# A change to a kernel

A Trainium2 kernel in raw Bass. Each change is traced through the code before it is run; then its result is given, and at the end why.

## The inputs

From the reference program:

~~~python
D_MODEL = 1024
BATCH = 1
SEQ = 1024
DEPTH = 2
DEC_BATCH = 8
DEC_SEQ = 1
PAST_LEN = 8192
PAGE_SIZE = 128
N_EVEN = (DEPTH + 1) // 2
N_ODD = DEPTH // 2
CHUNK = 64
EPS = 1e-6
NEG = -1e30
A_HEADS = 4
A_DK = 128
A_DV = 128
CONV_W = 4
A_QK = A_HEADS * A_DK
A_V = A_HEADS * A_DV
A_CONV_CH = 2 * A_QK + A_V
B_HEADS = 4
B_DK = 128
B_DV = 128
B_QK = B_HEADS * B_DK
B_V = B_HEADS * B_DV
ROPE_BASE = 10000.0
IN_A = A_CONV_CH + 2 * A_HEADS + A_V + 2 * B_QK + 2 * B_V
MIX_A = A_V + B_V
C_HEADS = 4
C_DK = 128
C_DV = 256
C_QK = C_HEADS * C_DK
C_V = C_HEADS * C_DV
IN_C = 2 * C_QK + 2 * C_V + 2 * C_HEADS
D_FF = 4 * D_MODEL
kernel_name = 'hybrid_gdn_retention_mlstm_step'
~~~

The reference program's inputs, by name, type and shape:

~~~text
x_prompt: float32 [1, 1024, 1024]
x_sample: float32 [8, 1, 1024]
state_conv_a: float32 [1, 8, 3, 1536]
state_delta_a: float32 [1, 8, 4, 128, 128]
state_ret_b: float32 [1, 8, 4, 128, 128]
state_mlstm_C: float32 [1, 8, 4, 128, 256]
state_mlstm_n: float32 [1, 8, 4, 128]
state_mlstm_m: float32 [1, 8, 4]
norm_mix_a: float32 [1, 1024]
w_in_a: float32 [1, 1024, 4104]
w_conv_a: float32 [1, 4, 1536]
a_log: float32 [1, 4]
dt_bias: float32 [1, 4]
gdn_gain: float32 [1, 128]
ret_gain: float32 [1, 128]
w_out_a: float32 [1, 1024, 1024]
norm_mix_c: float32 [1, 1024]
w_in_c: float32 [1, 1024, 3080]
b_gate_c: float32 [1, 8]
mlstm_gain: float32 [1, 256]
w_out_c: float32 [1, 1024, 1024]
norm_ffn: float32 [2, 1024]
w_up: float32 [2, 1024, 4096]
w_down: float32 [2, 4096, 1024]
final_gain: float32 [1024]
~~~

## The kernel

This version passes the check below. Parts that the changes do not touch are left out, as marked.

~~~python
from contextlib import ExitStack, contextmanager
import numpy as np
import concourse.bass as bass
from concourse import mybir
ALU = mybir.AluOpType
ACT = mybir.ActivationFunctionType
F32 = mybir.dt.float32
F32R = mybir.dt.float32r
P = 128
D_MODEL = 1024
SEQ = 1024
NB = 8
TOK = SEQ + NB
NT = 3
TT = TOK // NT
KC = D_MODEL // P
HEADS = 4
DK = 128
C = 128
# ... lines 20 to 23 left out
GROUPS = D_FF // D_MODEL
EPS = 1e-6
PAST_LEN = 8192
ROPE_BASE = 10000.0
# ... lines 28 to 45 stand in the diff
V_CONV = 48
V_M0 = V_CONV + 48
V_N0 = V_M0 + NB
V_HIST = V_N0 + HEADS * NB
V_ALL = V_HIST + 12 * 3 * NB
# ... lines 51 to 54 left out
class Tally:
    def __init__(self, eng, step):
        self.eng, self.step = eng, step
        self.n, self.names, self.last = {}, {}, None
        self.i, self.per = None, {}
# ... lines 60 to 64 left out
    def made(self, sem):
        key = sem.name
        self.n[key] = self.n.get(key, 0) + 1
        self.last = (sem, key)
        self.at = self._value(key)
        return sem, 1
    def stepped(self):
        return self.made(self.step)
    def settle(self):
        self.eng.wait_ge(self.last[0], self.at)
    def awaited(self, sem, by=1):
        key = "w " + sem.name
        self.n[key] = self.n.get(key, 0) + by
        return sem, self._value(key)
# ... lines 79 to 91 left out
def build(nc, io):
    with ExitStack() as ctx:
        def sem(name):
            return ctx.enter_context(nc.semaphore(name))
        base = (nc.sbuf_base + 31) // 32 * 32
        cursor = [base]
        def place(name, shape, dtype=F32, at=None):
            size = int(np.prod(shape[1:])) * 4
            if at is None:
                at = cursor[0]
                cursor[0] += (size + 31) // 32 * 32
            return nc.alloc_sbuf_tensor_at(name, list(shape), dtype, offset=at)
        R = TOK * 4
        raw = [place(f"w_raw{s}", [P, KC, P]) for s in range(2)]
        w_hi = [place(f"w_hi{s}", [P, KC, P], F32R) for s in range(2)]
        w_lo = [place(f"w_lo{s}", [P, KC, P], F32R) for s in range(2)]
        region = []
        ops = []
# ... lines 110 to 113 left out
        H = place("h", [P, KC, TOK])
        MIX = place("mix", [P, KC, TOK], at=h_at)
        extra = cursor[0]
        SSQ = place("ssq", [P, TOK])
        SQT = place("sq_third", [P, TOK])
        consts = place("consts", [P, K_ALL])
        vec = place("vec", [P, V_ALL])
# ... lines 121 to 123 left out
        convo = place("conv_out_rows", [P, 12, 3 + 3 * NB])
# ... lines 125 to 135 left out
        T_third = place("mlp_t", [P, TT], at=extra)
        U_third = place("mlp_u", [P, TT], at=extra + TT * 4)
        slots = []
        for layer in range(2):
# ... lines 140 to 145 stand in the diff
        rows_c = place("gate_rows_c", [P, TOK], at=h_at + 7 * R)
        ident, ones, causal = (consts[:, k:k + P] for k in (K_ID, K_ONE, K_CAUS))
        PJ = ctx.enter_context(nc.psum_tensor("proj", [P, NT, 512], F32))
        MB = [ctx.enter_context(nc.psum_tensor(f"bank{b}", [P, 512], F32)) for b in range(5)]
        w_loaded = [sem("w_loaded0"), sem("w_loaded1")]
# ... lines 151 to 156 stand in the diff
        state_in, state_final, stored = sem("state_in"), sem("state_final"), sem("stored")
        dve_step, act_step = sem("dve_step"), sem("act_step")
        setup_done = sem("setup_done")
        to_act, to_dve, to_pe = sem("to_act"), sem("to_dve"), sem("to_pe")
        act_to_pe = sem("act_to_pe")
        y_done = sem("y_done")
        full = {r: [sem(f"full_{r}{b}") for b in range(5)] for r in ("dve", "act")}
        drained = {r: [sem(f"drained_{r}{b}") for b in range(5)] for r in ("dve", "act")}
        def third(a, tt):
            return a[:, tt * TT:(tt + 1) * TT]
# ... lines 167 to 174 left out
        XR = {"mix0": 24, "xg1": 48, "hid0": 72, "xg2": 168, "mix1": 192, "xg3": 216, "hid1": 240}
        block = ctx.enter_context(nc.Block())
        @block.sync
        def _(sp):
# ... lines 179 to 185 left out
        def _(pool):
            def split(s, loads, done, free):
# ... lines 188 to 192 left out
                nc.gpsimd.tensor_tensor(w_lo[s][:], raw[s][:], w_hi[s][:].bitcast(F32),
                                        ALU.subtract).then_inc(w_split, 1)
# ... lines 195 to 201 left out
        def _(pe):
            n = Tally(pe, None)
            owner = [None] * 5
            def claim(b, reader):
                if owner[b]:
                    pe.wait_ge(drained[owner[b]][b], n.n["f" + owner[b] + str(b)])
                owner[b] = reader
            def publish(ins, b):
# ... lines 210 to 233 stand in the diff
                pe.wait_ge(ssq_added, 21 * (number + 1))
                for tt in range(NT):
                    claim(tt, "act")
                    publish(nc.tensor.matmul(MB[tt][:, 0:TT], ones, third(SSQ, tt), start=True, stop=True), tt)
            def over_partitions(lhs, src, reader):
# ... lines 239 to 241 left out
            def per_chunk(b, reader, half, f):
                claim(b, reader)
                for q in range(4):
                    last = f(MB[b][:, q * C:(q + 1) * C], 4 * half + q)
# ... lines 246 to 252 left out
            def sample_outer(values):
# ... lines 254 to 256 left out
                for j, v in enumerate(values):
                    last = nc.tensor.transpose(MB[4][0:NB, (j + 1) * P:(j + 2) * P], v, ident)
                publish(last, 4)
            def mixer_ab(s, h, delta):
# ... lines 261 to 341 left out
            def mixer_c(s, h):
# ... lines 343 to 363 left out
                for c in range(NC_):
# ... lines 365 to 374 left out
                    last = mm(MB[2][:, c:c + 1], chunk(QKW, c), ones[:, 0:1], False, True)
# ... lines 376 to 378 left out
                    for j, v in enumerate((chunk(V0, c), chunk(V1, c), ones[:, 0:1])):
                        last = mm(MB[3][:, j * P:j * P + v.shape[1]], chunk(Kd, c), v)
# ... lines 381 to 397 left out
                for j in range(2):
                    yield "outer"
                    pe.wait_ge(*n.awaited(to_pe))
                    for half in range(2):
                        claim(half, "dve")
                        publish(mm(MB[half][:], krow[0:NB, :], s[11][0:NB, half * 512:(half + 1) * 512]), half)
                yield "output"
                pe.wait_ge(*n.awaited(act_to_pe))
                for tt in range(NT):
# ... lines 407 to 416 stand in the diff
                for k in range(KC):
                    tile(t0 + 16 * g + k, (t0 + k) % 2, X)
                for k in range(KC):
                    tile(t0 + 16 * g + 8 + k, (t0 + k) % 2, Y, hid + 24 * g if k == 0 else None)
            def rows_turned(rows, count):
                pe.wait_ge(*n.awaited(to_pe))
                for half in range(2):
                    claim(half, "dve")
                    for q in range(4):
                        last = nc.tensor.transpose(MB[half][:, q * count:(q + 1) * count],
# ... lines 427 to 429 left out
            def projections(t0, count, X):
                for t in range(t0, t0 + count):
                    yield from tile_steps(t, t % 2, X)
            def weave(mixer, following, fill):
                for place in mixer:
                    for _ in range(fill[place]):
                        next(following, None)
                for _ in following:
                    pass
            XA, XB = ops
            pe.wait_ge(setup_done, 1)
            pe.wait_ge(consts_in, 32)
            tile(0, 0, XA, 0, first=True)
            norm_finish(0)
            for _ in projections(T_AB, 4, XA):
                pass
# ... lines 446 to 469 stand in the diff
            n = Tally(v, dve_step)
            tt_, ts_, stt = nc.vector.tensor_tensor, nc.vector.tensor_scalar, nc.vector.scalar_tensor_tensor
            def take(b):
                v.wait_ge(*n.awaited(full["dve"][b]))
                return MB[b]
            def done(b):
                return n.made(drained["dve"][b])
            def step(ins):
                ins.then_inc(*n.stepped())
                n.settle()
            def tell(sem):
                n.settle()
                v.sem_inc(*n.made(sem))
            def drain(t, tt, f):
                v.wait_ge(proj_full, 3 * t + tt + 1)
# ... lines 485 to 500 stand in the diff
            def project_steps(t, dst, scale=None):
                def f(ps, tt):
                    if scale is None:
                        return tt_(third(dst, tt), ps, third(rbc, tt), ALU.mult)
                    return stt(third(dst, tt), ps, scale, third(rbc, tt), ALU.mult, ALU.mult)
                for tt in range(NT):
                    drain(t, tt, f)
                    yield
            def projections(s, t0, u, count):
# ... lines 510 to 535 stand in the diff
                        step(nc.vector.tensor_copy(hi, m))
                        tt_(lo, m, hi.bitcast(F32), ALU.subtract).then_inc(x_ready, 1)
            def sample_outer(vm, j, pairs):
                step(tt_(cut(vm[0:NB, 0:NB * P], NB), rep(vrow[0:NB, j * P:(j + 1) * P], NB),
                         spread(consts[0:NB, K_ID:K_ID + NB], P), ALU.mult))
            def mixer_ab(s, h, delta, unit):
                def gate():
                    v.wait_ge(*n.awaited(to_dve))
                    step(stt(MIX[:, unit, :], s[16][:], 1.0, s[3][:], ALU.add, ALU.mult))
                def conv(x):
                    blk = x * HEADS + h
                    src, dst = s[x], s[4 + x]
# ... lines 548 to 561 left out
                if delta:
# ... lines 563 to 568 left out
                    for c in range(NC_):
                        last = ts_(chunk(s[11], c), chunk(s[7], c), gcol[:, c, h:h + 1], 0.0, ALU.subtract, ALU.min)
# ... lines 571 to 729 left out
            def mixer_c(s, h):
# ... lines 731 to 829 left out
                for half in range(2):
                    ps = take(2 + half)
                    for x in (12, 14):
                        o = chunk(s[x], 4 * half, 4)
                        last = tt_(o, o, ps[:], ALU.mult)
# ... lines 835 to 843 left out
            def mlp(t0, X, Y, number, gain, Xn):
                def up(t, c):
                    for tt in range(NT):
                        drain(t, tt, lambda ps, tt: tt_(T_third[:], ps, third(rbc, tt), ALU.mult))
                        v.wait_ge(proj_drained, 3 * t + tt + 1)
                        step(stt(U_third[:], T_third[:], 0.0, T_third[:], ALU.max, ALU.mult))
                        hi, lo = (y[:, c, tt * TT:(tt + 1) * TT] for y in Y)
                        step(nc.vector.tensor_copy(hi, U_third[:]))
                        tt_(lo, U_third[:], hi.bitcast(F32), ALU.subtract).then_inc(x_ready, 1)
                v.wait_ge(*n.awaited(rbc_ready))
                with n.loop(GROUPS - 1, {dve_step.name: 2 * NT * KC}) as g:
                    for c in range(KC):
                        up(t0 + 16 * g + c, c)
                    for c in range(KC):
                        for tt in range(NT):
                            hh = H[:, c, tt * TT:(tt + 1) * TT]
                            drain(t0 + 16 * g + 8 + c, tt, lambda ps, tt: tt_(hh, hh, ps, ALU.add))
                t1 = t0 + 16 * (GROUPS - 1)
                for c in range(KC):
# ... lines 863 to 869 stand in the diff
            v.wait_ge(consts_in, 32)
            for a, m in ((V_CONV, 48), (V_GDN, 4)):
                last = ts_(vec[:, a:a + m], vec[:, a:a + m], 0.5, None, ALU.mult)
            last.then_inc(setup_done, 1)
# ... lines 874 to 880 stand in the diff
            for tt in range(NT):
                v.wait_ge(proj_full, tt + 1)
                step(tt_(s[12][0:HEADS, tt * TT:(tt + 1) * TT], PJ[0:HEADS, tt, 0:TT], rbc[0:HEADS, tt * TT:(tt + 1) * TT], ALU.mult))
                tt_(rows_a[32:36, tt * TT:(tt + 1) * TT], PJ[32:36, tt, 0:TT],
                    rbc[32:36, tt * TT:(tt + 1) * TT], ALU.mult).then_inc(proj_drained, 1)
            v.wait_ge(proj_drained, NT)
            first = projections(s, T_AB, 0, 4)
            a = s[12][0:HEADS, :]
            ts_(a, a, vec[0:HEADS, V_DTB:V_DTB + 1], None, ALU.add).then_inc(*n.made(to_act))
# ... lines 890 to 898 left out
            ts_(rows_a[32:36, :], rows_a[32:36, :], 0.5, 0.5, ALU.mult, ALU.add).then_inc(*n.made(to_pe))
            for _ in first:
                pass
            for half in range(2):
                ps = take(half)
                nc.vector.tensor_copy(gcol[:, 4 * half:4 * half + 4, :], cut(ps[:, 0:4 * 36], 4)).then_inc(*done(half))
            n.settle()
            tell(to_act)
            v.wait_ge(*n.awaited(to_dve))
            step(stt(negbe[:], negbe[:], -1.0, gcol[:, :, 32:36], ALU.mult, ALU.mult))
            v.wait_ge(mask_in, 32)
# ... lines 910 to 920 stand in the diff
            v.wait_ge(h_spilled, 16 * KC)
            step(nc.vector.memset(rows_c[0:100, :], 0.0))
            I, F, B, Mr = (s[j][0:HEADS, :] for j in (12, 13, 14, 15))
            for tt in range(NT):
                v.wait_ge(proj_full, 3 * T_GC + tt + 1)
                step(tt_(I[:, tt * TT:(tt + 1) * TT], PJ[0:HEADS, tt, 0:TT], rbc[0:HEADS, tt * TT:(tt + 1) * TT], ALU.mult))
                tt_(F[:, tt * TT:(tt + 1) * TT], PJ[32:36, tt, 0:TT], rbc[32:36, tt * TT:(tt + 1) * TT],
                    ALU.mult).then_inc(proj_drained, 1)
            all_drained(T_GC)
            first = projections(s, T_C, 0, 6)
            step(ts_(I, I, vec[0:HEADS, V_BI:V_BI + 1], None, ALU.add))
            ts_(F, F, vec[0:HEADS, V_BF:V_BF + 1], None, ALU.add).then_inc(*n.made(to_act))
# ... lines 933 to 951 left out
            tt_(rows_c[96:100, :], I, B, ALU.subtract).then_inc(*n.made(to_pe))
# ... lines 953 to 956 left out
            for half in range(2):
                ps = take(half)
                nc.vector.tensor_copy(gcol[:, 4 * half:4 * half + 4, HEADS:2 * HEADS], cut(ps[:, 0:400], 4)[:, :, 64:68])
                nc.vector.tensor_copy(gcol[:, 4 * half:4 * half + 4, 0:HEADS],
# ... lines 961 to 975 stand in the diff
                stt(H[:, c, :], H[:, c, :], vcol(V_GAIN["final"] + c), rbc[:], ALU.mult, ALU.mult).then_inc(y_done, 1)
        @block.scalar
        def _(a):
# ... lines 979 to 981 left out
            def take(b):
                a.wait_ge(*n.awaited(full["act"][b]))
                return MB[b]
            def done(b):
                return n.made(drained["act"][b])
            def step(ins):
                ins.then_inc(*n.stepped())
                n.settle()
            def tell(sem):
                n.settle()
                a.sem_inc(*n.made(sem))
            def rsqrt_of_banks(dst, scale, sig):
                for tt in range(NT):
                    ps = take(tt)
# ... lines 996 to 1018 stand in the diff
                        ps = take(tt)
                        act(third(s[8], tt), ps[:, 0:TT], ACT.Copy).then_inc(*done(tt))
                act(s[16][:], s[3][:], ACT.Tanh, scale=0.5).then_inc(*n.made(to_dve))
                if delta:
                    a.wait_ge(*n.awaited(to_act))
                    act(s[10][:], s[4][:], ACT.Tanh).then_inc(*n.made(to_dve))
                    a.wait_ge(*n.awaited(to_act))
                    act(s[7][:], s[7][:], ACT.Exp)
                    act(s[11][:, 0:SEQ], s[11][:, 0:SEQ], ACT.Exp).then_inc(*n.made(to_dve))
                    a.wait_ge(*n.awaited(to_act))
                    act(s[10][:], s[4][:], ACT.Square).then_inc(*n.made(act_to_pe))
                    a.wait_ge(*n.awaited(to_act))
                    act(s[12][:], s[5][:], ACT.Tanh).then_inc(*n.made(to_dve))
                    a.wait_ge(*n.awaited(to_act))
                    act(s[12][:], s[5][:], ACT.Square).then_inc(*n.made(act_to_pe))
                    a.wait_ge(*n.awaited(to_act))
                    act(s[13][:], s[6][:], ACT.Tanh).then_inc(*n.made(to_dve))
                    nc.scalar.preload_act_table_set(LNEXP)
                    for sq in (10, 12):
                        rsqrt_of_banks(s[sq], 1.0, to_dve)
                    OT = s[6]
                else:
                    for x in range(2):
                        rot = s[(12, 14)[x]]
                        act(rot[0:64, :], s[x][64:128, :], ACT.Copy)
                        act(rot[64:128, :], s[x][0:64, :], ACT.Copy).then_inc(*n.made(to_dve))
                    OT = s[11]
                for c in range(NC_):
# ... lines 1047 to 1060 stand in the diff
                last.then_inc(*n.made(to_dve))
                a.wait_ge(*n.awaited(to_act))
                act(s[11][:, 0:SEQ], s[11][:, 0:SEQ], ACT.Exp)
                for j in (8, 10):
                    act(small[:, j * NB:(j + 1) * NB], small[:, j * NB:(j + 1) * NB], ACT.Exp)
                for tt in range(NT):
                    ps = take(tt)
                    act(third(s[6], tt), ps[:, 0:TT], ACT.Exp).then_inc(*done(tt))
                n.settle()
                tell(to_dve)
                for c in range(NC_):
                    for j, x in enumerate((12, 14)):
# ... lines 1073 to 1078 stand in the diff
                store(io["p_n"][h], S[:, 2 * P:2 * P + 1])
                store(io["s_n"][h], vec[:, V_N0 + h * NB:V_N0 + (h + 1) * NB])
                a.wait_ge(*n.awaited(to_act))
                act(s[10][:], s[12][:], ACT.Square)
                act(s[11][:], s[14][:], ACT.Square).then_inc(*n.made(act_to_pe))
                nc.scalar.preload_act_table_set(LNEXP)
                rsqrt_of_banks(s[10], 1.0 / (2 * P), to_dve)
            a.dma_start(consts[:], io["consts"]).then_inc(consts_in, 16)
            a.dma_start(vec[:], io["vec"]).then_inc(consts_in, 16)
            for c in range(KC):
# ... lines 1089 to 1098 stand in the diff
            a.wait_ge(mask_in, 16)
            a.dma_start(levels[:], io["levels"].rearrange("p (l m) -> p l m", l=LEVELS)).then_inc(mask_in, 16)
            s = slots[0]
            a.wait_ge(*n.awaited(to_act))
# ... lines 1103 to 1107 left out
            act(rows_a[32:36, :], rows_a[32:36, :], ACT.Tanh, scale=0.5).then_inc(*n.made(to_dve))
            a.wait_ge(*n.awaited(to_act))
            act(negbe[:], gcol[:, :, 0:HEADS], ACT.Exp).then_inc(*n.made(to_dve))
            for u in range(2 * HEADS):
                if u == HEADS:
                    a.wait_ge(proj_drained, 3 * (T_AB + 4 * u))
# ... lines 1114 to 1127 stand in the diff
            s = slots[1]
            a.dma_start(s[11][0:HEADS, :], io["scan_mask"]).then_inc(mask_in, 16)
            a.wait_ge(*n.awaited(to_act))
# ... lines 1131 to 1133 left out
            act(t, t, ACT.Ln, bias=eps[0:HEADS, 1:2]).then_inc(*n.made(to_dve))
            a.wait_ge(*n.awaited(to_act))
            store(io["p_m"], s[15][0:HEADS, SEQ - 1:SEQ])
            store(io["s_m"], s[15][0:HEADS, SEQ:TOK])
# ... lines 1138 to 1152 stand in the diff
    i = np.arange(P)
    consts = np.zeros((P, K_ALL), f)
    consts[:, K_ID:K_ID + P] = np.eye(P)
# ... lines 1156 to 1182 left out
def kernel(x_prompt, x_sample, state_conv_a, state_delta_a, state_ret_b, state_mlstm_C, state_mlstm_n, state_mlstm_m,
# ... lines 1184 to 1187 left out
    def arr(a):
        return np.asarray(a)
    f = np.float32
    def tiles_of(w, rows, cols):
        w = arr(w)[rows:rows + D_MODEL]
        return [w[:, c:c + P].reshape(KC, P, P).transpose(1, 0, 2) for c in cols]
# ... lines 1194 to 1198 left out
    def mlp_tiles(layer):
        out = []
        for g in range(GROUPS):
# ... lines 1202 to 1219 stand in the diff
    for name, a in (("mix_a", arr(norm_mix_a)[0]), ("ffn0", arr(norm_ffn)[0]), ("mix_c", arr(norm_mix_c)[0]),
                    ("ffn1", arr(norm_ffn)[1]), ("final", arr(final_gain))):
        vec[:, V_GAIN[name]:V_GAIN[name] + KC] = a.reshape(KC, P).T
    vec[:, V_GDN] = arr(gdn_gain)[0]
# ... lines 1224 to 1245 left out
    io = {k: nc.dram_tensor(k, a.shape, F32, kind="ExternalInput").ap() for k, a in ins.items()}
    io.update({k: nc.dram_tensor(k, s, F32, kind="ExternalOutput").ap() for k, s in outs.items()})
    io["h_spill"] = nc.dram_tensor("h_spill", (KC, P, TOK), F32, kind="Internal").ap()
# ... lines 1249 to 1260 left out
    return tuple(np.ascontiguousarray(o) for o in out)
~~~

## The check

Each version is built for the chip and then run in the instruction-level simulator with its race detector on. The run must end, and the outputs must be finite and agree with the reference within bounds. A version can fail by a data race, a semaphore race, a deadlock, NaN or inf, wrong values, a read of memory that it has not written, or a refusal by the build. The simulator fills memory that was never written with NaN and refuses most reads of bytes that still belong to an earlier tile. The race detector takes semaphore waits and drains, with what follows from them, as order. Queue order serves between TensorE's matmuls and transposes, except in the row-tile case below; on another engine it does not order a compute instruction's write after an earlier compute instruction's read, whatever the distance. It also counts as data races, when nothing orders them, two engines on one PSUM bank and 32-partition quadrant, reads included; two matmuls from different row tiles of one tiling mode into one bank and quadrant; and two Pool instructions in which different Q7 cores both read or both write the same 16 partitions, the cores being counted from each operand's start partition. A wait on an engine's compute instruction covers its earlier compute instructions. Most reads of SBUF or PSUM bytes last written under another tensor's name are refused, padding included.

## Change 1, to the kernel above

~~~diff
--- before.py
+++ after.py
@@ -28,18 +28,24 @@
 QSCALE = DK ** -0.5
 T_AB = 1
 T_OUTA = T_AB + 2 * HEADS * 4
-T_MLP0 = T_OUTA + KC
+T_MLP0 = T_OUTA + KC + 1
 T_GC = T_MLP0 + GROUPS * 2 * KC
 T_C = T_GC + 1
 T_OUTC = T_C + HEADS * 6
-T_MLP1 = T_OUTC + KC
+T_MLP1 = T_OUTC + KC + 1
 TILES = T_MLP1 + GROUPS * 2 * KC
+KTAIL = (1, 2)
+PARTIAL = ((3, 0, 1, 2), (4, 5, 2, 3))
+ORDER = ((3, 4, 0, 5, 1, 6, 2, 7), (4, 0, 5, 6, 2, 1, 3, 7))
+IN_TURN = tuple(range(KC))
 DELTA_FILL = {"conv q": 20, "conv k": 16, "conv v": 14, "norm": 2, "operands": 8, "level": 0, "scan": 1,
               "state": 1, "residual": 1, "values": 0, "sample": 2, "rows": 2, "outer": 4, "output": 6}
 RETENTION_FILL = {"gate": 5, "rope q": 10, "rope k": 10, "operands": 8, "scan": 8,
                   "state": 4, "sample": 4, "rows": 5, "outer": 6, "output": 8}
 MLSTM_FILL = {"gate 0": 12, "gate 1": 8, "operands": 8, "scan": 10,
               "state": 6, "den": 4, "sample": 8, "rows": 8, "outer": 10, "output": 14}
+MLSTM_LAST_FILL = {"gate 0": 4, "gate 1": 4, "operands": 6, "scan": 6,
+                   "state": 3, "den": 3, "sample": 3, "rows": 4, "outer": 6, "output": 13}
 V_GAIN = {"mix_a": 0, "ffn0": 8, "mix_c": 16, "ffn1": 24, "final": 32}
 V_GDN, V_RET, V_ML = 40, 41, 42
 V_DTB, V_ALOG, V_BI, V_BF = 44, 45, 46, 47
@@ -140,6 +146,10 @@
             r0 = region[1 - layer]
             slots.append([place(f"s{layer}_{i}", [P, TOK], at=r0 + i * R) for i in range(16)]
                          + [place(f"s{layer}_{16 + i}", [P, TOK], at=extra + i * R) for i in range(2)])
+        tail_w = [(place("tail_hi0", [P, 4, P], F32R, at=region[1] + 15 * R),
+                   place("tail_lo0", [P, 4, P], F32R, at=region[1] + 15 * R + 4 * P * 4)),
+                  (place("tail_hi1", [P, 8, P], F32R, at=region[0] + 7 * R),
+                   place("tail_lo1", [P, 8, P], F32R, at=region[0] + 15 * R))]
         ss_c = place("sample_C", [P, NB, 2 * P], at=region[0] + 8 * R)
         levels = place("levels", [P, LEVELS, P], at=h_at + 6 * R)
         rows_a = place("gate_rows_a", [P, TOK], at=h_at + 7 * R)
@@ -151,6 +161,7 @@
         w_hi_done, w_split = sem("w_hi_done"), sem("w_split")
         proj_full, proj_drained = sem("proj_full"), sem("proj_drained")
         x_ready = sem("x_ready")
+        mix_hi, h_added, rows_stored = sem("mix_hi"), sem("h_added"), sem("rows_stored")
         sq_made, ssq_added, rbc_ready = sem("sq_made"), sem("ssq_added"), sem("rbc_ready")
         consts_in, h_in = sem("consts_in"), [sem(f"h_in{i}") for i in range(KC)]
         h_spilled, mask_in, bconst_in = sem("h_spilled"), sem("mask_in"), sem("bconst_in")
@@ -210,24 +221,24 @@
                 key = "f" + owner[b] + str(b)
                 n.n[key] = n.n.get(key, 0) + 1
                 ins.then_inc(full[owner[b]][b], 1)
-            def tile(t, slot, X, ready=None, first=False):
-                for _ in tile_steps(t, slot, X, ready, first):
+            def tile(t, slot, X, ready=None, first=False, order=IN_TURN):
+                for _ in tile_steps(t, slot, X, ready, first, order):
                     pass
-            def tile_steps(t, slot, X, ready=None, first=False):
+            def tile_steps(t, slot, X, ready=None, first=False, order=IN_TURN):
                 hi, lo = X
                 pe.wait_ge(w_split, t + 1)
                 for tt in range(NT):
                     if not first:
                         pe.wait_ge(proj_drained, 3 * t + tt - 2)
-                    for k in range(KC):
+                    for at, k in enumerate(order):
                         if ready is not None:
-                            pe.wait_ge(x_ready, ready + 3 * k + tt + 1)
+                            pe.wait_ge(x_ready, ready + 3 * at + tt + 1)
                         for j, (w, x) in enumerate(((w_hi, hi), (w_hi, lo), (w_lo, hi))):
                             last = nc.tensor.matmul(PJ[:, tt, 0:TT], w[slot][:, k, :],
                                                     x[:, k, tt * TT:(tt + 1) * TT],
-                                                    start=(k == 0 and j == 0),
-                                                    stop=(k == KC - 1 and j == 2))
-                        if k == KC - 1:
+                                                    start=(at == 0 and j == 0),
+                                                    stop=(at == len(order) - 1 and j == 2))
+                        if at == len(order) - 1:
                             last.then_inc(proj_full, 1)
                         yield
             def norm_finish(number):
@@ -407,10 +418,36 @@
                     claim(tt, "act")
                     mm(MB[tt][:, 0:TT], ones, third(s[10], tt), True, False)
                     publish(mm(MB[tt][:, 0:TT], ones, third(s[11], tt), False, True), tt)
-            def mlp(t0, X, Y, ready, hid):
+            def out_partial(layer, t0, X, ready):
+                pe.wait_ge(proj_drained, 3 * t0 + 3)
+                pe.sem_inc(proj_full, 3)
+                for j in range(4):
+                    t = t0 + 1 + j
+                    yield from tile_steps(t, t % 2, X, ready if j == 0 else None,
+                                          order=IN_TURN[:KC - KTAIL[layer]])
+            def out_rest(layer, t0, X, ready):
+                hi, lo = X
+                thi, tlo = tail_w[layer]
+                t, kt = t0 + 5, KTAIL[layer]
+                pe.wait_ge(x_ready, ready + 3 * KC)
+                for chunk_ in ORDER[layer]:
+                    if chunk_ not in PARTIAL[layer]:
+                        tile(t, t % 2, X)
+                        t += 1
+                        continue
+                    n0 = PARTIAL[layer].index(chunk_)
+                    for tt in range(NT):
+                        claim(tt, "dve")
+                        for k in range(kt):
+                            for j, (w, x) in enumerate(((thi, hi), (thi, lo), (tlo, hi))):
+                                last = nc.tensor.matmul(MB[tt][:, 0:TT], w[:, k * 4 + n0, :],
+                                                        x[:, KC - kt + k, tt * TT:(tt + 1) * TT],
+                                                        start=(k == 0 and j == 0), stop=(k == kt - 1 and j == 2))
+                        publish(last, tt)
+            def mlp(t0, X, Y, ready, hid, order):
                 with n.loop(GROUPS - 1, {}) as g:
                     for k in range(KC):
-                        tile(t0 + 16 * g + k, (t0 + k) % 2, X, ready if k == 0 else None)
+                        tile(t0 + 16 * g + k, (t0 + k) % 2, X, ready if k == 0 else None, order=order)
                     for k in range(KC):
                         tile(t0 + 16 * g + 8 + k, (t0 + k) % 2, Y, hid + 24 * g if k == 0 else None)
                 g = GROUPS - 1
@@ -446,24 +483,24 @@
             rows_turned(rows_a, 36)
             for u in range(2 * HEADS):
                 mixer = mixer_ab(slots[0], u % HEADS, u < HEADS)
-                following = projections(T_AB + 4 * u + 4, 4 if u < 2 * HEADS - 1 else 0, XA)
+                following = (projections(T_AB + 4 * u + 4, 4, XA) if u < 2 * HEADS - 1
+                             else out_partial(0, T_OUTA, XA, XR["mix0"]))
                 weave(mixer, following, DELTA_FILL if u < HEADS else RETENTION_FILL)
-            for k in range(KC):
-                tile(T_OUTA + k, (T_OUTA + k) % 2, XA, XR["mix0"] if k == 0 else None)
+            out_rest(0, T_OUTA, XA, XR["mix0"])
             norm_finish(1)
-            mlp(T_MLP0, XB, XA, XR["xg1"], XR["hid0"])
+            mlp(T_MLP0, XB, XA, XR["xg1"], XR["hid0"], ORDER[0])
             tile(T_GC, T_GC % 2, XB, XR["xg2"])
             norm_finish(2)
             for _ in projections(T_C, 6, XB):
                 pass
             rows_turned(rows_c, 100)
             for u in range(HEADS):
-                following = projections(T_C + 6 * u + 6, 6 if u < HEADS - 1 else 0, XB)
-                weave(mixer_c(slots[1], u), following, MLSTM_FILL)
-            for k in range(KC):
-                tile(T_OUTC + k, (T_OUTC + k) % 2, XB, XR["mix1"] if k == 0 else None)
+                following = (projections(T_C + 6 * u + 6, 6, XB) if u < HEADS - 1
+                             else out_partial(1, T_OUTC, XB, XR["mix1"]))
+                weave(mixer_c(slots[1], u), following, MLSTM_FILL if u < HEADS - 1 else MLSTM_LAST_FILL)
+            out_rest(1, T_OUTC, XB, XR["mix1"])
             norm_finish(3)
-            mlp(T_MLP1, XA, XB, XR["xg3"], XR["hid1"])
+            mlp(T_MLP1, XA, XB, XR["xg3"], XR["hid1"], ORDER[1])
             norm_finish(4)
         @block.vector
         def _(v):
@@ -485,16 +522,20 @@
                 f(PJ[:, tt, 0:TT], tt).then_inc(proj_drained, 1)
             def vcol(k):
                 return vec[:, k:k + 1]
-            def norm_chunk(c, tt, number, gain, X):
+            def norm_chunk(c, at, tt, number, gain, X, hi_by_act=False):
                 hh = H[:, c, tt * TT:(tt + 1) * TT]
+                if hi_by_act:
+                    v.wait_ge(*n.awaited(sq_made))
                 if X is not None:
                     hi, lo = (x[:, c, tt * TT:(tt + 1) * TT] for x in X)
-                    step(ts_(hi, hh, vcol(gain + c), None, ALU.mult))
+                    if not hi_by_act:
+                        step(ts_(hi, hh, vcol(gain + c), None, ALU.mult))
                     stt(lo, hh, vcol(gain + c), hi.bitcast(F32), ALU.mult, ALU.subtract).then_inc(x_ready, 1)
-                v.wait_ge(*n.awaited(sq_made))
-                if c:
+                if not hi_by_act:
+                    v.wait_ge(*n.awaited(sq_made))
+                if at:
                     tt_(third(SSQ, tt), third(SSQ, tt), third(SQT, tt), ALU.add).then_inc(ssq_added, 1)
-                    v.wait_ge(ssq_added, 21 * number + 3 * (c - 1) + tt + 1)
+                    v.wait_ge(ssq_added, 21 * number + 3 * (at - 1) + tt + 1)
             def project(t, dst, scale=None):
                 for _ in project_steps(t, dst, scale):
                     pass
@@ -510,26 +551,59 @@
                 order = (3, 0, 1, 2) if count == 4 else (4, 5, 2, 3, 0, 1)
                 for j in range(count):
                     yield from project_steps(t0 + count * u + j, s[order[j]], QSCALE if (count, order[j]) == (6, 1) else None)
-            def weave(mixer, following, fill):
+            def weave(mixer, following, fill, per=KC):
                 steps = 0
                 for place in mixer:
-                    for _ in range((steps + fill[place]) // KC - steps // KC):
+                    for _ in range((steps + fill[place]) // per - steps // per):
                         next(following, None)
                     steps += fill[place]
                 for _ in following:
                     pass
             def all_drained(t):
                 v.wait_ge(proj_drained, 3 * t + 3)
-            def residual(t0, c, number, gain, X, reload=False, wait=True):
-                if reload:
-                    v.wait_ge(h_in[c], 16 * reload)
+            def residual(t, c, at, number, gain, X):
                 for tt in range(NT):
                     hh = H[:, c, tt * TT:(tt + 1) * TT]
-                    drain(t0 + c, tt, lambda ps, tt: tt_(hh, hh, ps, ALU.add))
-                    v.wait_ge(proj_drained, 3 * (t0 + c) + tt + 1)
-                    norm_chunk(c, tt, number, gain, X)
-            def mix_split(X, t_last):
-                for c in range(KC):
+                    drain(t, tt, lambda ps, tt: tt_(hh, hh, ps, ALU.add))
+                    v.wait_ge(proj_drained, 3 * t + tt + 1)
+                    norm_chunk(c, at, tt, number, gain, X)
+            def out_start(layer, t0, X):
+                for c in range(KC - KTAIL[layer]):
+                    v.wait_ge(*n.awaited(mix_hi))
+                    for tt in range(NT):
+                        hi, lo = (x[:, c, tt * TT:(tt + 1) * TT] for x in X)
+                        tt_(lo, MIX[:, c, tt * TT:(tt + 1) * TT], hi.bitcast(F32), ALU.subtract).then_inc(x_ready, 1)
+                    if c == 0:
+                        v.wait_ge(w_split, t0 + 1)
+                        m = 4 * KTAIL[layer]
+                        for dst, src in zip(tail_w[layer], (w_hi, w_lo)):
+                            last = nc.vector.tensor_copy(dst[:], src[t0 % 2][:, 0:m, :].bitcast(F32))
+                        step(last)
+                        v.sem_inc(proj_drained, 3)
+            def out_partial(s, layer, t0):
+                for j in range(4):
+                    dst = s[PARTIAL[layer][j]]
+                    for tt in range(NT):
+                        drain(t0 + 1 + j, tt, lambda ps, tt: nc.vector.tensor_copy(third(dst, tt), ps))
+                        yield
+            def out_rest(s, layer, t0, number, gain, X, loads):
+                t = t0 + 5
+                for at, c in enumerate(ORDER[layer]):
+                    v.wait_ge(h_in[c], 16 * loads)
+                    if c not in PARTIAL[layer]:
+                        residual(t, c, at, number, gain, X)
+                        t += 1
+                        continue
+                    for tt in range(NT):
+                        ps = take(tt)
+                        hh, part = H[:, c, tt * TT:(tt + 1) * TT], third(s[c], tt)
+                        tt_(part, part, ps[:, 0:TT], ALU.add).then_inc(*done(tt))
+                        n.settle()
+                        tt_(hh, hh, part, ALU.add).then_inc(*n.made(h_added))
+                        n.settle()
+                        norm_chunk(c, at, tt, number, gain, X)
+            def mix_split(X, layer):
+                for c in range(KC - KTAIL[layer], KC):
                     for tt in range(NT):
                         hi, lo = (x[:, c, tt * TT:(tt + 1) * TT] for x in X)
                         m = MIX[:, c, tt * TT:(tt + 1) * TT]
@@ -863,7 +937,7 @@
                     up(t1 + c, c)
                 v.wait_ge(x_ready, XR["hid0" if number == 2 else "hid1"] + 24 * GROUPS)
                 for c in range(KC):
-                    residual(t1 + 8, c, number, gain, Xn)
+                    residual(t1 + 8 + c, c, c, number, gain, Xn)
             XA, XB = ops
             nc.vector.memset(eps[:, 0:1], EPS)
             nc.vector.memset(eps[:, 1:2], 1.0)
@@ -874,7 +948,7 @@
             for c in range(KC):
                 v.wait_ge(h_in[c], 16)
                 for tt in range(NT):
-                    norm_chunk(c, tt, 0, V_GAIN["mix_a"], XA)
+                    norm_chunk(c, c, tt, 0, V_GAIN["mix_a"], XA, hi_by_act=True)
             s = slots[0]
             step(nc.vector.memset(rows_a[0:36, :], 0.0))
             v.wait_ge(*n.awaited(rbc_ready))
@@ -910,11 +984,14 @@
             for u in range(2 * HEADS):
                 all_drained(T_AB + 4 * u + 3)
                 tell(to_act)
-                following = projections(s, T_AB, u + 1, 4) if u < 2 * HEADS - 1 else iter(())
-                weave(mixer_ab(s, u % HEADS, u < HEADS, u), following, DELTA_FILL if u < HEADS else RETENTION_FILL)
-            mix_split(XA, T_OUTA - 1)
-            for c in range(KC):
-                residual(T_OUTA, c, 1, V_GAIN["ffn0"], XB, reload=2)
+                mixer = mixer_ab(s, u % HEADS, u < HEADS, u)
+                if u < 2 * HEADS - 1:
+                    weave(mixer, projections(s, T_AB, u + 1, 4), DELTA_FILL if u < HEADS else RETENTION_FILL)
+                else:
+                    out_start(0, T_OUTA, XA)
+                    weave(mixer, out_partial(s, 0, T_OUTA), RETENTION_FILL, KC - KTAIL[0])
+            mix_split(XA, 0)
+            out_rest(s, 0, T_OUTA, 1, V_GAIN["ffn0"], XB, 2)
             mlp(T_MLP0, XB, XA, 2, V_GAIN["mix_c"], XB)
             s = slots[1]
             v.wait_ge(*n.awaited(rbc_ready))
@@ -961,15 +1038,17 @@
                                       cut(ps[:, 0:400], 4)[:, :, 96:100]).then_inc(*done(half))
             tell(to_act)
             v.wait_ge(*n.awaited(to_dve))
-            v.wait_ge(stored, n.awaited(stored, 48)[1])
+            v.wait_ge(stored, n.awaited(stored, 32)[1])
             for u in range(HEADS):
                 all_drained(T_C + 6 * u + 5)
                 tell(to_act)
-                following = projections(s, T_C, u + 1, 6) if u < HEADS - 1 else iter(())
-                weave(mixer_c(s, u), following, MLSTM_FILL)
-            mix_split(XB, T_OUTC - 1)
-            for c in range(KC):
-                residual(T_OUTC, c, 3, V_GAIN["ffn1"], XA, reload=3)
+                if u < HEADS - 1:
+                    weave(mixer_c(s, u), projections(s, T_C, u + 1, 6), MLSTM_FILL)
+                else:
+                    out_start(1, T_OUTC, XB)
+                    weave(mixer_c(s, u), out_partial(s, 1, T_OUTC), MLSTM_LAST_FILL, KC - KTAIL[1])
+            mix_split(XB, 1)
+            out_rest(s, 1, T_OUTC, 3, V_GAIN["ffn1"], XA, 3)
             mlp(T_MLP1, XA, XB, 4, V_GAIN["final"], None)
             v.wait_ge(*n.awaited(rbc_ready))
             for c in range(KC):
@@ -996,23 +1075,38 @@
                     act(third(dst, tt), ps[:, 0:TT], ACT.Ln, bias=eps[:, 0:1], scale=scale).then_inc(*done(tt))
                 n.settle()
                 act(dst[:], dst[:], ACT.Exp, scale=-0.5).then_inc(*n.made(sig))
-            def squares(c, tt, number):
+            def squares(c, at, tt, number):
                 hh = H[:, c, tt * TT:(tt + 1) * TT]
-                if c >= 2:
-                    a.wait_ge(ssq_added, 21 * number + 3 * (c - 2) + tt + 1)
-                act(third(SQT if c else SSQ, tt), hh, ACT.Square).then_inc(sq_made, 1)
-            def norm_of(t0, number, after=None):
-                for c in range(KC):
+                if at >= 2:
+                    a.wait_ge(ssq_added, 21 * number + 3 * (at - 2) + tt + 1)
+                act(third(SQT if at else SSQ, tt), hh, ACT.Square).then_inc(sq_made, 1)
+            def norm_of(t0, number, after=None, layer=None):
+                t = t0
+                for at, c in enumerate(IN_TURN if layer is None else ORDER[layer]):
+                    partial = layer is not None and c in PARTIAL[layer]
                     for tt in range(NT):
-                        a.wait_ge(proj_drained, 3 * (t0 + c) + tt + 1)
-                        squares(c, tt, number)
+                        if partial:
+                            a.wait_ge(*n.awaited(h_added))
+                        else:
+                            a.wait_ge(proj_drained, 3 * t + tt + 1)
+                        squares(c, at, tt, number)
+                    t += not partial
                     if after:
                         after(c)
                 rsqrt_of_banks(rbc, 1.0 / D_MODEL, rbc_ready)
             def store(dst, src):
                 a.dma_start(dst, src).then_inc(stored, 16)
-            def mixer_ab(s, h, delta):
+            def mix_high(layer, X):
+                for c in range(KC - KTAIL[layer]):
+                    act(X[0][:, c, :], MIX[:, c, :], ACT.Copy).then_inc(mix_hi, 1)
+            def reload(src, base, chunks):
+                for c in chunks:
+                    a.wait_ge(x_ready, base + 3 * c + 3)
+                    a.dma_start(H[:, c, :], src[c]).then_inc(h_in[c], 16)
+            def mixer_ab(s, h, delta, start=None, midway=None):
                 a.wait_ge(*n.awaited(to_act))
+                if start:
+                    start()
                 a.dma_start(s[9][:, 0:NB * P], io["state_a" if delta else "state_b"][h]).then_inc(state_in, 16)
                 if delta:
                     for tt in range(NT):
@@ -1047,14 +1141,18 @@
                     ps = take(2)
                     act(chunk(OT, c), ps[:, 0:C], ACT.Copy).then_inc(*done(2))
                 n.settle()
+                if midway:
+                    midway()
                 a.wait_ge(*n.awaited(to_act))
                 store(io["s_state_a" if delta else "s_state_b"][h], s[9][:, 0:NB * P])
                 store(io["p_state_a" if delta else "p_state_b"][h], S[:, 0:P])
                 act(s[12][:], OT[:], ACT.Square).then_inc(*n.made(act_to_pe))
                 nc.scalar.preload_act_table_set(LNEXP)
                 rsqrt_of_banks(s[12], 1.0 / DK, to_dve)
-            def mixer_c(s, h):
+            def mixer_c(s, h, start=None, midway=None):
                 a.wait_ge(*n.awaited(to_act))
+                if start:
+                    start()
                 a.dma_start(ss_c[:], io["state_c"][h].rearrange("p (b v) -> p b v", b=NB)).then_inc(state_in, 16)
                 for j in range(2):
                     last = act(s[16 + j][:], s[4 + j][:], ACT.Tanh, scale=0.5)
@@ -1073,6 +1171,8 @@
                         ps = take(j)
                         act(chunk(s[x], c), ps[:, 0:C], ACT.Copy).then_inc(*done(j))
                 tell(to_dve)
+                if midway:
+                    midway()
                 a.wait_ge(*n.awaited(to_act))
                 store(io["s_state_c"][h].rearrange("p (b v) -> p b v", b=NB), ss_c[:])
                 store(io["p_state_c"][h], S[:, 0:2 * P])
@@ -1089,10 +1189,13 @@
                 a.dma_start(H[:, c, :], io["x"][c]).then_inc(h_in[c], 16)
             a.dma_start(slots[0][11][0:HEADS, :], io["scan_mask"]).then_inc(mask_in, 16)
             a.wait_ge(setup_done, 1)
+            XH = ops[0][0]
             for c in range(KC):
                 a.wait_ge(h_in[c], 16)
                 for tt in range(NT):
-                    squares(c, tt, 0)
+                    act(XH[:, c, tt * TT:(tt + 1) * TT], H[:, c, tt * TT:(tt + 1) * TT], ACT.Copy,
+                        scale=vec[:, V_GAIN["mix_a"] + c:V_GAIN["mix_a"] + c + 1])
+                    squares(c, c, tt, 0)
             nc.scalar.preload_act_table_set(LNEXP)
             rsqrt_of_banks(rbc, 1.0 / D_MODEL, rbc_ready)
             a.wait_ge(x_ready, 24)
@@ -1114,14 +1217,14 @@
                     a.dma_start(s[4][:], io["cos"]).then_inc(bconst_in, 16)
                     a.dma_start(s[5][:], io["sin"]).then_inc(bconst_in, 16)
                     a.dma_start(s[8][:, 0:8 * P], io["retention"]).then_inc(bconst_in, 16)
-                mixer_ab(s, u % HEADS, u < HEADS)
-            def reload(src, base):
-                for c in range(KC):
-                    a.wait_ge(x_ready, base + 3 * c + 3)
-                    a.dma_start(H[:, c, :], src[c]).then_inc(h_in[c], 16)
-            reload(io["x"], XR["mix0"])
-            store(io["conv_rows"], convo[:].rearrange("p a b -> p (a b)"))
-            norm_of(T_OUTA, 1)
+                if u < 2 * HEADS - 1:
+                    mixer_ab(s, u % HEADS, u < HEADS)
+                else:
+                    mixer_ab(s, u % HEADS, False, lambda: mix_high(0, ops[0]),
+                             lambda: reload(io["x"], XR["mix0"], [c for c in ORDER[0] if c < KC - KTAIL[0]]))
+            a.dma_start(io["conv_rows"], convo[:].rearrange("p a b -> p (a b)")).then_inc(rows_stored, 16)
+            reload(io["x"], XR["mix0"], range(KC - KTAIL[0], KC))
+            norm_of(T_OUTA + 5, 1, layer=0)
             def spill(c):
                 a.dma_start(io["h_spill"][c], H[:, c, :]).then_inc(h_spilled, 16)
             norm_of(T_MLP0 + 16 * (GROUPS - 1) + 8, 2, spill)
@@ -1138,15 +1241,19 @@
             a.wait_ge(*n.awaited(to_act))
             act(gcol[:, :, HEADS:2 * HEADS], gcol[:, :, HEADS:2 * HEADS], ACT.Exp).then_inc(*n.made(to_dve))
             for u in range(HEADS):
-                mixer_c(s, u)
-            reload(io["h_spill"], XR["mix1"])
-            norm_of(T_OUTC, 3)
+                if u < HEADS - 1:
+                    mixer_c(s, u)
+                else:
+                    mixer_c(s, u, lambda: mix_high(1, ops[1]),
+                            lambda: reload(io["h_spill"], XR["mix1"], [c for c in ORDER[1] if c < KC - KTAIL[1]]))
+            reload(io["h_spill"], XR["mix1"], range(KC - KTAIL[1], KC))
+            norm_of(T_OUTC + 5, 3, layer=1)
             norm_of(T_MLP1 + 16 * (GROUPS - 1) + 8, 4)
             for c in range(KC):
                 a.wait_ge(y_done, c + 1)
                 a.dma_start(io["y"][c], H[:, c, :]).then_inc(stored, 16)
-            total = 16 * (2 * 2 * HEADS + 1 + 2 + 4 * HEADS + KC)
-            a.wait_ge(stored, total)
+            a.wait_ge(stored, 16 * (2 * 2 * HEADS + 2 + 4 * HEADS + KC))
+            a.wait_ge(rows_stored, 16)
             a.wait_ge(h_spilled, 16 * KC)
 def shape_constants():
     f = np.float32
@@ -1202,18 +1309,26 @@
             out += tiles_of(w_up[layer], 0, range(g * D_MODEL, (g + 1) * D_MODEL, P))
             out += tiles_of(w_down[layer], g * D_MODEL, range(0, D_MODEL, P))
         return out
+    def out_tiles(w, layer):
+        tail = np.zeros((P, KC, P), f)
+        for k in range(KTAIL[layer]):
+            for j, c in enumerate(PARTIAL[layer]):
+                r = (KC - KTAIL[layer] + k) * P
+                tail[:, 4 * k + j] = w[r:r + P, c * P:(c + 1) * P]
+        full = [c for c in ORDER[layer] if c not in PARTIAL[layer]]
+        return [tail] + tiles_of(w, 0, [c * P for c in (*PARTIAL[layer], *full)])
     wa, wc = arr(w_in_a)[0], arr(w_in_c)[0]
     tiles = [gate_tile(wa, 1536, 1540)]
     for h in range(HEADS):
         tiles += tiles_of(wa, 0, [1544 + h * P, h * P, 512 + h * P, 1024 + h * P])
     for h in range(HEADS):
         tiles += tiles_of(wa, 0, [3592 + h * P, 2056 + h * P, 2568 + h * P, 3080 + h * P])
-    tiles += tiles_of(arr(w_out_a)[0], 0, range(0, D_MODEL, P)) + mlp_tiles(0)
+    tiles += out_tiles(arr(w_out_a)[0], 0) + mlp_tiles(0)
     tiles += [gate_tile(wc, 3072, 3076)]
     for h in range(HEADS):
         tiles += tiles_of(wc, 0, [2048 + 2 * h * P, 2048 + (2 * h + 1) * P, 1024 + 2 * h * P, 1024 + (2 * h + 1) * P,
                                   h * P, 512 + h * P])
-    tiles += tiles_of(arr(w_out_c)[0], 0, range(0, D_MODEL, P)) + mlp_tiles(1)
+    tiles += out_tiles(arr(w_out_c)[0], 1) + mlp_tiles(1)
     assert len(tiles) == TILES
     w_all = np.stack(tiles).reshape(TILES, P, KC * P)
     vec = np.zeros((P, V_ALL), f)
~~~

### Trace

1. The hunks in order:
- Constants: one extra tile per output projection, KTAIL, PARTIAL, ORDER, MLSTM_LAST_FILL.
- `tail_w`: tensors laid over slot bytes.
- Semaphores `mix_hi`, `h_added`, `rows_stored`.
- PE: `tile_steps` takes an order; `out_partial` and `out_rest` are new; the mlp order changes.
- DVE: `norm_chunk` with `hi_by_act`, `weave` with `per`, `residual`, `out_start`, `out_partial`, `out_rest`, `mix_split`; the `stored` wait goes from 48 to 32.
- ACT: `squares`, `norm_of`, `mix_high`, `reload`, start and midway hooks, XH writes, final totals.
- Host: `out_tiles`.

2. Tile numbers. T_OUTA=33, T_MLP0=42, T_GC=106, T_C=107, T_OUTC=131, T_MLP1=140, TILES=204. `out_tiles` returns 1 tail + 4 partial + 4 full = 9, matching KC+1. PE uses t0+1..t0+4 for the partials and starts the full tiles at t0+5. The loops of sync and Pool are left out; TILES stays even, as 202 was.

3. Tail tile handshake, t0=33. Does a w slot get refilled while DVE copies it? DVE waits `w_split` 34, copies hi and lo, runs `step(last)`, then `sem_inc(proj_drained, 3)`, taking it from 99 to 102. PE waits for 102 and only then does `pe.sem_inc(proj_full, 3)`. A `sem_inc` is no completion signal for PE's own matmuls, but 99 drains already show tiles 0..32 finished. DVE's drain of tile 34 waits for proj_full 103, which is consistent. The copied bytes reach PE through the same proj_drained wait. Lo reads hi on Pool, so `w_split` also covers w_hi.

4. Tail bytes. Layer 0: R=4128; hi and lo take 2048 each at region[1]+15R, inside `s0_15`. Layer 1: 4096 each at 7R and 15R of region[0], below ss_c at 8R and inside `s1_15`. Does the last mixer touch those slots? The printed lines of retention use 0-5, 8, 9, 11, 12, 14 and 16; those of mixer_c use 4, 5, 6, 10-12, 14, 16, 17 and ss_c. The names QKW, Kd, V0 and V1 are bound on left-out lines, so this stays open. The printed s[15] use, for p_m and s_m, ends at the `stored` wait.

5. When does the next norm overwrite the tails? XB lo chunk 7 is 15R of region[1]; XA hi and lo chunk 7 are 7R and 15R of region[0]. Both ORDER rows end in 7, with every partial chunk before it, and DVE's `take(tt)` for the last partial follows PE's last tail read.

6. Partials. s[3], s[0], s[1], s[2] are the bytes of XB hi chunks 3, 0, 1, 2. Of XB, `norm_chunk(c)` writes only hi c and lo c (slot 8+c). For chunk c the part is read by `tt_(hh, hh, part)` and `n.settle()` passes before hi is written. The last partial drain on DVE is covered by the `step` in `mix_split`, whose wait is on a later DVE instruction. PE's MB[0..2] are claimed as "dve" and released by `done(tt)`.

7. MIX into XA hi. Might ACT read an unfinished unit or overwrite an operand in use? DVE runs `all_drained(T_AB+4u+3)` (99 at u=7), then `tell(to_act)`; `mix_high` runs after that wait. All earlier projections have then finished reading XA, and units 0..6 precede those drains. In layer 1 chunks 0..5 come from heads 0..2. DVE's lo waits on `mix_hi`: 7, then 6 more, which the Tally accumulates to 13.

8. x_ready. out_start gives 21 and mix_split 3 in layer 0; 18 and 6 in layer 1: 24 each, so XR holds. PE partial tiles wait for 24+3*at+tt+1 with at up to 6, at most 45, all given before the mixer. `out_rest` waits for 48.

9. Reload over MIX. Chunk c loads only after x_ready base+3c+3; the lo subtraction waited on mix_hi, so both readers of MIX chunk c are covered. Midway loads only chunks below 7 (6 in layer 1), while the running unit writes the rest. DVE waits `h_in[c]` for 32, then 48. The h_spill read still lies behind DVE's h_spilled wait through to_act.

10. Weave pace. Can PE and DVE lock? A PE group needs the group three before it drained. Layer 1 has 6 steps per group and fills up to 13: from S=6a+r, the new need is a+ceil((r+13)/6)-3, at most a, already drained at the previous place. Layer 0 has 7 per group and fills up to 10, which is looser.

11. Does the faster layer 0 pace clobber a slot? Taking the dict order as one yield each up to "operands": gate 5 gives 0 drains, rope q 15 gives 2 instead of 1 (still s[3]), operands 33 gives 4 in both. In scan, 49 gives 7 against 6, so s[1] is hit earlier, after rope k. Drain 12 (s[2], last third) comes at 84, earlier as well. The exact yields are left out. Layer 1 is slower than before: 20/6=3 against 38/8=4, and 41/6=6 against 80/8=10.

12. Norm 0. ACT writes XH, then Square increments `sq_made`; DVE waits for it before reading hi, and that wait covers the earlier Copy. The scale is a [P,1] operand of vec, which the Trainium skill's ScalarE page allows; vec is in by `setup_done`. SSQ and SQT counts use `at`: a square at position 2 waits for 3*0+tt+1, given by the add at position 1.

13. Norms 1 and 3. DVE emits x_ready in ORDER; PE's mlp waits on the same order by `at`. ACT takes `h_added` for partials and 3t+tt+1 for full chunks, with t from t0+5 stepping only on full ones. The mlp residual passes `t1 + 8 + c`, equal to the old t0+c.

14. Stores. conv_rows moves to rows_stored, so 48 becomes 32 for p_m and s_m, and the final total loses its one. convo has a place of its own, so dropping that wait frees no shared bytes. Whether the last state store from s[9] ends before XB lo chunk 1 is written rests on left-out mixer waits; the 32 being exactly p_m plus s_m indicates the mixers count their own stores.

15. Weights. The tail index 4k+j on the host equals `k * 4 + n0` on PE. The partial covers rows 0..6 (0..5 in layer 1) and the tail the rest. The start and stop flags follow `at` and k.

16. No fault was found in the printed lines. The riskiest new access is the tail copy into slots 15 and 7 before a running mixer; on the release side ORDER ending in 7 and `take(tt)` close it, while its freedom inside the mixer is unseen. The forecast is a pass, with a slot conflict as the remaining risk.

Verdict before the run: it passes the check (chance of passing: 77 in 100).

### Result

The version passed the check.

## Why change 1 passed

A near version failed with a semaphore race:

~~~text
SemaphoreRace: DVE (I-16768) waits for semaphore $126 stored >= 256, which can be met by Activation (I-20588) (incremented it to 240), Activation (I-20589) (incremented it to 256) and also by Activation (I-20589) (incremented it to 256), Activation (I-20600) (incremented it to 272): on hardware the wait may pass after either.
~~~

From that version to this one:

~~~diff
--- before.py
+++ after.py
@@ -162,5 +162,5 @@
         proj_full, proj_drained = sem("proj_full"), sem("proj_drained")
         x_ready = sem("x_ready")
-        mix_hi, h_added = sem("mix_hi"), sem("h_added")
+        mix_hi, h_added, rows_stored = sem("mix_hi"), sem("h_added"), sem("rows_stored")
         sq_made, ssq_added, rbc_ready = sem("sq_made"), sem("ssq_added"), sem("rbc_ready")
         consts_in, h_in = sem("consts_in"), [sem(f"h_in{i}") for i in range(KC)]
@@ -1039,5 +1039,5 @@
             tell(to_act)
             v.wait_ge(*n.awaited(to_dve))
-            v.wait_ge(stored, n.awaited(stored, 48)[1])
+            v.wait_ge(stored, n.awaited(stored, 32)[1])
             for u in range(HEADS):
                 all_drained(T_C + 6 * u + 5)
@@ -1223,5 +1223,5 @@
                     mixer_ab(s, u % HEADS, False, lambda: mix_high(0, ops[0]),
                              lambda: reload(io["x"], XR["mix0"], [c for c in ORDER[0] if c < KC - KTAIL[0]]))
-            store(io["conv_rows"], convo[:].rearrange("p a b -> p (a b)"))
+            a.dma_start(io["conv_rows"], convo[:].rearrange("p a b -> p (a b)")).then_inc(rows_stored, 16)
             reload(io["x"], XR["mix0"], range(KC - KTAIL[0], KC))
             norm_of(T_OUTA + 5, 1, layer=0)
@@ -1253,6 +1253,6 @@
                 a.wait_ge(y_done, c + 1)
                 a.dma_start(io["y"][c], H[:, c, :]).then_inc(stored, 16)
-            total = 16 * (2 * 2 * HEADS + 1 + 2 + 4 * HEADS + KC)
-            a.wait_ge(stored, total)
+            a.wait_ge(stored, 16 * (2 * 2 * HEADS + 2 + 4 * HEADS + KC))
+            a.wait_ge(rows_stored, 16)
             a.wait_ge(h_spilled, 16 * KC)
 def shape_constants():
~~~

The easiest place to break was the `stored` count at the end of layer 0. Eight `mixer_ab` units store two states each, which gives 16 × 16 = 256.

In the kernel before the change, `reload(io["x"], XR["mix0"])` came before the conv_rows store. It waited for `x_ready` values from `mix_split`, which follows the last mixer on DVE.

Now the midway reload needs only the `x_ready` values that `out_start` gives before that mixer. The conv_rows store now stands ahead of the reload of chunk 7, which still waits for `mix_split`, so it can be issued while the last state stores are in flight.

The near version still counted it on `stored`. Its message shows DVE's wait for 256 being met by I-20588 and I-20589, or by I-20589 and I-20600. The last is conv_rows: it reaches 272, and conv_rows is the seventeenth store counted there, after the sixteen state stores. The DVE wait is likely in a left-out mixer line.

This version sends conv_rows to `.then_inc(rows_stored, 16)`. The later wait drops from 48 to 32, ending at 288 instead of 304, and the final total from 688 to 672, with `a.wait_ge(rows_stored, 16)` added.

The rule comes from the message; the Trainium skill's DMA page agrees that two DMAs in flight sharing a semaphore let a count pass before the earlier one has landed.

On a chip. No chip run of this version is shown, and a pass in the simulator leaves that open.

The trace in hindsight. The forecast was right, but the trace passed over the place that nearly broke. Step 14 came closest: it recounted 48 to 32 and the final total, yet of the conv_rows move it asked only whether "dropping that wait frees no shared bytes". It never asked why conv_rows needed its own semaphore once it stood ahead of the reload of chunk 7.



Its inference that "the mixers count their own stores" is supported by the message's wait for 256. Steps 4, 5, 6 and 11 rest partly on left-out bindings and yields. The pass settles their open doubts about slots 15 and 7 and the faster pace for the simulator only.

To carry over. When a change moves a DMA ahead of a wait that used to hold it back, list every wait on the semaphore it increments and check that none can be met by its increments in place of an earlier DMA's. If one can, a separate semaphore and recounted thresholds, as here, keep the count exact.
